# A change to a kernel

A Trainium2 kernel in raw Bass. Each change is traced through the code before it is run; then its result is given, and at the end why.

## The inputs

From the reference program:

~~~python
D_MODEL = 2048
BATCH = 1
SEQ = 256
DEPTH = 1
MIX_WIDTH = D_MODEL
ATT_WIDTH = MIX_WIDTH // 2
HGRN_WIDTH = MIX_WIDTH - ATT_WIDTH
HEAD_DIM = 128
N_ATT_HEADS = ATT_WIDTH // HEAD_DIM
N_KV_GROUPS = 2
HEADS_PER_GROUP = N_ATT_HEADS // N_KV_GROUPS
KV_WIDTH = N_KV_GROUPS * HEAD_DIM
CMP_BLOCK = 32
CMP_STRIDE = 16
SEL_BLOCK = 64
N_SEL = 16
WINDOW = 512
Q_BLOCK = 64
FORCE_BONUS = 1.0e4
ROPE_THETA = 10000.0
HGRN_HEAD_DIM = 128
N_HGRN_HEADS = HGRN_WIDTH // HGRN_HEAD_DIM
HGRN_CHUNK = 64
N_EXPERT_GROUPS = 4
EXPERTS_PER_GROUP = 8
N_EXPERTS = N_EXPERT_GROUPS * EXPERTS_PER_GROUP
EXPERT_TOP_K = 2
D_EXPERT = 512
IN_COLS = ATT_WIDTH + 6 * KV_WIDTH + 3 * N_ATT_HEADS + 4 * HGRN_WIDTH
EPS = 1e-6
kernel_name = 'hybrid_nsa_hgrn2_hmoe_block'
_drawn_inputs = setup_inputs
def setup_inputs(seed: int = 0) -> dict:
    key = jax.random.key(seed)
    ks = jax.random.split(key, 32)
    f32 = jnp.float32
    def nrm(k, shape, scale):
        return jax.random.normal(k, shape, f32) * scale
    L, D = DEPTH, D_MODEL
    offset = jax.random.randint(ks[2], (BATCH, 1), 0, 1024, dtype=jnp.int32)
    return {
        'x': nrm(ks[0], (BATCH, SEQ, D), 1.0),
        'c': nrm(ks[1], (BATCH, D), 1.0),
        'positions': offset + jnp.arange(SEQ, dtype=jnp.int32)[None, :],
        'w_ada': nrm(ks[3], (L, D, 6 * D), 0.5 * D ** -0.5),
        'b_ada': nrm(ks[4], (L, 6 * D), 0.02),
        'g_pre_mix': 1.0 + nrm(ks[5], (L, D), 0.05),
        'g_post_mix': 1.0 + nrm(ks[6], (L, D), 0.05),
        'g_pre_ffn': 1.0 + nrm(ks[7], (L, D), 0.05),
        'g_post_ffn': 1.0 + nrm(ks[8], (L, D), 0.05),
        'w_in': nrm(ks[9], (L, D, IN_COLS), D ** -0.5),
        'w_out': nrm(ks[10], (L, MIX_WIDTH, D), MIX_WIDTH ** -0.5),
        'cmp_pe_k': nrm(ks[11], (L, CMP_BLOCK, HEAD_DIM), 0.02),
        'cmp_w1_k': nrm(ks[12], (L, CMP_BLOCK * HEAD_DIM, HEAD_DIM), (CMP_BLOCK * HEAD_DIM) ** -0.5),
        'cmp_w2_k': nrm(ks[13], (L, HEAD_DIM, HEAD_DIM), HEAD_DIM ** -0.5),
        'cmp_pe_v': nrm(ks[14], (L, CMP_BLOCK, HEAD_DIM), 0.02),
        'cmp_w1_v': nrm(ks[15], (L, CMP_BLOCK * HEAD_DIM, HEAD_DIM), (CMP_BLOCK * HEAD_DIM) ** -0.5),
        'cmp_w2_v': nrm(ks[16], (L, HEAD_DIM, HEAD_DIM), HEAD_DIM ** -0.5),
        'hgrn_lb_logits': nrm(ks[17], (L + 1, HGRN_WIDTH), 0.5),
        'hgrn_g_norm': 1.0 + nrm(ks[18], (L, HGRN_WIDTH), 0.05),
        'w_group': nrm(ks[19], (L, D, N_EXPERT_GROUPS), D ** -0.5),
        'b_group': nrm(ks[20], (L, N_EXPERT_GROUPS), 0.01),
        'w_router': nrm(ks[21], (L, D, N_EXPERTS), D ** -0.5),
        'b_router': nrm(ks[22], (L, N_EXPERTS), 0.01),
        'w_gate': nrm(ks[23], (L, N_EXPERT_GROUPS, EXPERTS_PER_GROUP, D, D_EXPERT), D ** -0.5),
        'w_up': nrm(ks[24], (L, N_EXPERT_GROUPS, EXPERTS_PER_GROUP, D, D_EXPERT), D ** -0.5),
        'w_down': nrm(ks[25], (L, N_EXPERT_GROUPS, EXPERTS_PER_GROUP, D_EXPERT, D), D_EXPERT ** -0.5),
    }
def setup_inputs(seed=0):
    import zlib
    import numpy as np
    out = dict(_drawn_inputs(seed))
    spreads = {}
    factors = {'g_post_ffn': 3.885,
     'cmp_pe_k': 64.0,
     'cmp_pe_v': 8.0,
     'b_group': 3.158,
     'b_router': 6.414}
    for name, (base, spread) in spreads.items():
        noise = np.random.default_rng([zlib.crc32(name.encode()), seed]).standard_normal(out[name].shape)
        drawn = base * np.exp(spread * noise) if base else spread * noise
        out[name] = jnp.asarray(drawn.astype(out[name].dtype))
    for name, factor in factors.items():
        out[name] = (out[name] * factor).astype(out[name].dtype)
    return out
~~~

## The kernel

This version passes the check below. Parts that the changes do not touch are left out, as marked.

~~~python
from contextlib import ExitStack
import numpy as np
import concourse.bass as bass
from concourse import mybir
ALU = mybir.AluOpType
ACT = mybir.ActivationFunctionType
AX = mybir.AxisListType.X
F32 = mybir.dt.float32
I32 = mybir.dt.int32
U32 = mybir.dt.uint32
P = 128
D = 2048
S = 256
TT = S // P
# ... lines 15 to 17 left out
KVG = 2
BLK = 512
NC_CMP = 15
CMP_LEN, CMP_STRIDE = 32, 16
NGRP, EPG = 4, 8
NE = NGRP * EPG
FE = 512
CAP = 64
EPS = 1e-6
# ... lines 27 to 35 left out
TQ, TKC, TVC, THQ, THF, TKS, TKW = 0, 8, 10, 12, 20, 28, 30
# ... lines 37 to 62 left out
    for tt in range(TT):
        tok = tt * P + r[:, None]
        c = np.arange(16)[None, :]
        seen = (c < NC_CMP) & (c * CMP_STRIDE + CMP_LEN - 1 <= tok)
        t[:, C_CNEG + 16 * tt:C_CNEG + 16 * tt + 16] = np.where(seen, 0.0, NEG)
        t[:, C_C01 + 16 * tt:C_C01 + 16 * tt + 16] = seen
    t[:, C_IOTA:C_IOTA + 64] = np.arange(64)[None, :]
    t[:, C_SUM:C_SUM + 160] = (r % 32)[:, None] == (np.arange(160) % 32)[None, :]
    t[:, C_TWO:C_TWO + 36] = r[:, None] % 64 == np.arange(36)[None, :]
    inv = (np.float32(10000.0) ** (-np.arange(0, HD, 2, dtype=np.float32) / np.float32(HD))).astype(np.float32)
    t[:, C_INVF] = np.concatenate([inv, inv])
    return t
STAGES = {
    "tensor_stages": ["vectors_T", "gates_mm", "gates_T", "rec", "cmp_out", "cmp_scores", "pcT", "gains_T", "logits_mm",
                      "logits_T", "ranks", "over_sum"],
    "scalar_stages": ["silc_ready", "x_sd", "lb_exp", "trig", "h_ready_act", "gates_sig", "forget_sig", "q_and_g_silu",
                      "forget_log", "rec_squares", "rec_sd", "cmp_silu", "pc_exp", "y_sd", "x2_sd",
# ... lines 80 to 87 stand in the diff
class Signal:
    def __init__(self, sem):
        self.sem = sem
        self.n = 0
class Lane:
    def __init__(self, eng, own):
        self.eng = eng
        self.own = own
        self.last = None
    def do(self, ins, sig=None):
        sig = sig or self.own
        ins.then_inc(sig.sem, 1)
        sig.n = sig.n + 1
        self.last = (sig, sig.n)
# ... lines 102 to 119 stand in the diff
        def sb(name, shape, dt=F32):
            return ctx.enter_context(nc.sbuf_tensor(name, shape, dt))
        sems = {}
        def sig(name):
            if name in STAGE_OF:
                stages, n = STAGE_OF[name]
                counted = sig(stages)
                assert counted.n == n - 1, name
                return counted
            if name not in sems:
                sems[name] = Signal(ctx.enter_context(nc.semaphore(name)))
            return sems[name]
        def wait(eng, name, n=1):
            if name in STAGE_OF:
                name, n = STAGE_OF[name]
            eng.wait_ge(sig(name).sem, n)
        def inc(ins, name):
            counted = sig(name)
            ins.then_inc(counted.sem, 1)
            counted.n = counted.n + 1
        ring = sb("ring", [P, HB, 8, BLK])
        RX = sb("RX", [P, 4096])
        RH = sb("RH", [P, 4096])
        RT = sb("RT", [P, 32, 256])
        RN = sb("RN", [P, 5120])
# ... lines 145 to 151 left out
        ones = sb("ones", [P, P])
# ... lines 153 to 157 left out
        rti = sb("rti", [P, 16], U32)
        cwo = sb("cwo", [P, TT, NE])
        wk = sb("wk", [P, TT, 2])
        flag = sb("flag", [P, 1], I32)
# ... lines 162 to 168 left out
        rt = silf[:, 0:256]
# ... lines 170 to 198 left out
        hid = RN[:, 2304:2816]
# ... lines 200 to 205 left out
        dhid, dsil, dhidT = hid, sil, RN[:, 0:512]
        GB = [4, 5, 6]
        posi = RG[:, 0, 3 * S:4 * S].bitcast(I32)
        bank = [ctx.enter_context(nc.psum_tensor(f"bank{i}", [P, BLK], F32)) for i in range(8)]
# ... lines 210 to 222 left out
        def _(sp):
            def send(s, src, name=None, value=0):
                if name:
                    wait(sp, name, value)
                dst = half(s)
                if src.shape[1] == CMP_LEN:
                    dst = ring[:, s, :, :].rearrange("p a b -> p (a b)").rearrange("p (a b) -> p a b", a=CMP_LEN)
                sp.dma_start(dst, src).then_inc(sig(f"landed{s}").sem, 16)
# ... lines 231 to 288 left out
            wait(sp, "flag_ready")
            over = nc.sync.value_load(flag[0:1, 0:1], min_val=0, max_val=2 * S)
            wait(sp, "expert_used", NE * HB)
            with sp.If(over > 0):
                with sp.Fori(0, NE) as e:
# ... lines 294 to 298 left out
                    sp.sem_inc(sig("dense_here").sem, 1)
            with sp.Else():
                sp.nop()
            wait(sp, "out0")
            sp.dma_start(out[0:P, :], x_t[:, 0, :]).then_inc(sig("stored").sem, 16)
            wait(sp, "out1")
# ... lines 305 to 307 left out
        def _(pe):
            mm = nc.tensor.matmul
# ... lines 310 to 318 left out
            inc(last, "vectors_T")
# ... lines 320 to 329 left out
            def ada_sum(t, slot, n, b=0):
                pe.wait_ge(sig("part_copied").sem, part_number(n)) if not isinstance(n, int) or n > 0 else None
                for r in range(4):
                    if r % 2 == 0:
                        landed(2 * slot + r // 2, t)
                    for j in range(4):
                        k = 4 * r + j
                        last = mm(bank[b][32 * j:32 * j + 32, :], silc[:, k, :], ring[:, 2 * slot + k // 8, k % 8, :],
# ... lines 338 to 341 left out
            def ada_cols(n, steps=None):
# ... lines 343 to 348 left out
                for j in range(4):
                    last = mm(bank[7][:, j * P:(j + 1) * P], part[:, j * P:(j + 1) * P], ones[:, :], start=True, stop=True)
# ... lines 351 to 363 left out
            for k in range(KT):
                last = mm(bank[5][0:N_GATES, 0:S], wg24[:, k, :], hT[:, k, :], start=k == 0, stop=k == KT - 1)
            inc(last, "gates_mm")
            def fill_feature_tile(s0, t, c, b, n, release, full=None):
                if n is not None:
                    pe.wait_ge(sig(f"taken{b}").sem, n + 1)
                for k in range(KT):
                    if k % 8 == 0:
                        landed(s0 + k // 8, t)
                    last = mm(bank[b][:, 0:S], ring[:, s0 + k // 8, k % 8, c:c + P], hT[:, k, :], start=k == 0, stop=k == KT - 1)
# ... lines 374 to 379 left out
            def fill_token_tile(s0, t, c, w, tt, b, n, release, src, full=None):
                if n is not None:
                    pe.wait_ge(sig(f"taken{b}").sem, n + 1)
                for k in range(KT):
                    if k % 8 == 0:
                        landed(s0 + k // 8, t)
                    last = mm(bank[b][:, 0:w], src(k)[:, tt * P:(tt + 1) * P], ring[:, s0 + k // 8, k % 8, c:c + w],
# ... lines 387 to 410 left out
            inc(last, "gates_T")
# ... lines 412 to 426 left out
            def level(n):
# ... lines 428 to 436 left out
                if s == 128:
                    for h in range(NH):
                        last = mm(bank[3 + h // 4][:, (h % 4) * P:(h % 4 + 1) * P], z[:, h, 0:P], z[:, h, P:S], start=True, stop=True)
                elif s == 64:
                    for tt in range(TT):
                        for h in range(NH):
                            t0 = tt * P
                            last = mm(bank[5 + tt][0:64, h * 64:(h + 1) * 64], z[:, h, t0:t0 + 64], z[:, h, t0 + 64:t0 + P],
                                      start=True, stop=True)
                elif s == 32:
                    for h in range(NH):
                        for tt in range(TT):
                            for q in range(2):
                                t0 = tt * P + q * 64
                                last = mm(bank[3][64 * q:64 * q + 32, (tt * NH + h) * 32:(tt * NH + h + 1) * 32],
                                          z[:, h, t0:t0 + 32], z[:, h, t0 + 32:t0 + 64], start=True, stop=True,
                                          skip_group_check=True)
                else:
                    for h in range(NH):
                        for tt in range(TT):
                            for q in range(4):
# ... lines 458 to 460 left out
                                last = mm(bank[4 + n % 3][32 * q:32 * q + 32, (tt * NH + h) * 32:(tt * NH + h + 1) * 32],
                                          kk, qq, start=True, stop=True, skip_group_check=True)
                last.then_inc(sig("products").sem, 1)
            def rec_out():
                wait(pe, "decay_ready")
                for tt in range(TT):
                    for h in range(NH):
                        o = bank[3 + 2 * tt + h // 4][:, (h % 4) * P:(h % 4 + 1) * P]
                        for jt in range(tt + 1):
                            aT = at[:, h, tt * P:(tt + 1) * P] if jt == 0 else at[:, h, S:S + P]
                            last = mm(o, aT, htok[:, h // 4, jt, (h % 4) * P:(h % 4 + 1) * P], start=jt == 0, stop=jt == tt)
                inc(last, "rec")
# ... lines 473 to 481 left out
            def rope(n):
# ... lines 483 to 488 left out
                last = mm(bank[3 + n % 2][:, :], cst[:, C_ROT:C_ROT + P], RT[:, c0:c0 + 2, :], start=True, stop=True)
# ... lines 490 to 502 left out
            for v in range(2):
# ... lines 504 to 507 left out
                for r in range(8):
                    for j in range(4):
                        q = 4 * r + j
                        last = mm(bank[5 + v][32 * j:32 * j + 32, 0:P], blkv[:, q, :], w1v[:, q, :],
# ... lines 512 to 519 left out
            for v in range(2):
                wait(pe, "cmp_part", v + 1)
                last = mm(bank[5 + v][:, 256:256 + 160], RX[:, 2048 + v * P:2048 + (v + 1) * P], cst[:, C_SUM:C_SUM + 160], start=True, stop=True)
# ... lines 523 to 526 left out
            last = mm(bank[3][:, 0:P], w2[:, 0, :], cmph[:, 0, 0:P], start=True, stop=True)
            for g in range(KVG):
                last = mm(bank[4][:, g * P:(g + 1) * P], cmph[:, 1, 16 * g:16 * g + P], w2[:, 1, :], start=True, stop=True)
            inc(last, "cmp_out")
# ... lines 531 to 536 left out
            for tt in range(TT):
                for h in range(NH):
                    last = mm(bank[2][:, (tt * NH + h) * 16:(tt * NH + h + 1) * 16], RT[:, TQ + h, tt * P:(tt + 1) * P],
                              kcT[:, h // 4, 0:16], start=True, stop=True)
            inc(last, "cmp_scores")
            def scores(h):
                g = h // 4
                for br, tk in enumerate((TKS, TKW)):
# ... lines 545 to 547 left out
                    for tt in range(TT):
                        c0, n = (0, P) if tt == 0 else (P, 2 * P)
                        mm(bank[b][:, c0:c0 + n], RT[:, TQ + h, tt * P:(tt + 1) * P], RT[:, tk + g, 0:n], start=True, stop=False)
                        last = mm(bank[b][:, c0 + n - P:c0 + n], ident, cst[:, C_NEG:C_NEG + P], start=False, stop=True)
# ... lines 552 to 562 left out
            def values(h):
# ... lines 564 to 569 left out
                mm(o[:, 0:S], vc4[32 * (h % 4):32 * (h % 4) + 32, g, :], pcT[32 * (h % 4):32 * (h % 4) + 32, g, :],
                   start=True, stop=False)
                for br in range(2):
                    wait(pe, f"probsT_copied{br}", h + 1)
                    v = vtok[:, br, :, g * P:(g + 1) * P]
                    mm(o[:, 0:S], v[:, 0, :], probsT[:, h % 2, br, 0:S], start=False, stop=False)
                    last = mm(o[:, P:S], v[:, 1, :], probsT[:, h % 2, br, S:S + P], start=False, stop=br == 1)
# ... lines 577 to 583 left out
            inc(last, "pcT")
            wait(pe, "pcT_copied")
# ... lines 586 to 601 left out
            for n in range(4):
                t, pair_ = full_block(OUT0 + n)
                for tt in range(TT):
                    b = 2 * n + tt
                    if b == 2:
                        wait(pe, "gains_ready")
                        inc(tr(bank[7][0:2 * KT, 0:P], gcol, ident), "gains_T")
                    if b == 7:
                        wait(pe, "gains_T_copied")
                    fill_token_tile(2 * pair_, t, 0, BLK, tt, b, None, tt == 1, mixed, "y_half")
            wait(pe, "xn2_ready_act")
            transpose_tokens("xn2_ready", xn2, "x2")
            for half_ in range(2):
                wait(pe, f"x2_copied{half_}", 4)
            wait(pe, "router_in", 32)
            for k in range(KT):
                r0 = 64 * (k % 2)
                last = mm(bank[6][r0:r0 + 36, 0:S], wrt[:, k, :], h2T[:, k, :], start=k < 2, stop=k >= KT - 2,
                          skip_group_check=True)
            inc(last, "logits_mm")
            wait(pe, "logits_biased")
            for tt in range(TT):
                last = mm(bank[7][:, tt * 64:tt * 64 + 36], part[:, tt * P:(tt + 1) * P], cst[:, C_TWO:C_TWO + 36], start=True, stop=True)
            inc(last, "logits_T")
            wait(pe, "chosen")
            mm(bank[7][:, 128:160], cst[:, C_UP:C_UP + P], sel[:, 0, :], start=True, stop=True)
# ... lines 628 to 635 stand in the diff
                    if m >= 3:
                        pe.wait_ge(sig("gathered_used").sem, (n - 1) * 4 + 1)
                    elif not isinstance(n, int):
                        pe.wait_ge(sig("gathered_used").sem, (n - 1) * 4)
                    for k in range(4 * m, 4 * m + 4):
                        for tt in range(TT):
                            last = mm(bank[GB[m % 3]][:, (k % 4) * P:(k % 4 + 1) * P], xn2[:, tt, k * P:(k + 1) * P],
# ... lines 643 to 648 stand in the diff
                pe.wait_ge(sig("rows_copied").sem, n * 4 + 2)
                for i in range(8):
                    if i >= 4:
                        pe.wait_ge(sig("scatter_added").sem, (n - 1) * 8 + (i - 3))
                    tt, c = i // 4, i % 4
                    mm(bank[4 + i % 4][:, :], ohwT[:, tt * P:(tt + 1) * P], rows[:, c * BLK:(c + 1) * BLK],
                       start=True, stop=True).then_inc(sig("scattered").sem, 1)
            def pair(p, gather_next, scatter_last=True):
                for q in range(2):
                    e = p * 2 + q
                    for k in range(KT):
                        if q == 0 and k % 4 == 0:
                            pe.wait_ge(sig("gathered_used").sem, p * 4 + (k // 4 + 1))
                        if k % 8 == 0:
                            for s in range(2):
                                pe.wait_ge(sig(f"expert_landed{2 * (k // 8) + s}").sem, e * 16 + 16)
                        for s in range(2):
                            last = mm(bank[0][64 * s:64 * s + 64, :], tokT[:, k, q * CAP:(q + 1) * CAP],
# ... lines 667 to 681 left out
                    for f in range(4):
                        last = tr(bank[1][:, f * P:(f + 1) * P], hid[:, f * P:(f + 1) * P], ident)
                    last.then_inc(sig("hiddenT").sem, 1)
                    pe.wait_ge(sig("rows_copied").sem, e * 2 + 2)
                    pe.wait_ge(sig("hiddenT_copied").sem, e + 1)
                    for k in range(4):
# ... lines 688 to 690 left out
                        for n in (0, 2, 1, 3):
                            last = mm(bank[2 + n % 2][64 * (n // 2):64 * (n // 2) + 64, :], hidT[:, k * CAP:(k + 1) * CAP],
# ... lines 693 to 700 left out
            wait(pe, "flag_ready")
            over = nc.tensor.value_load(flag[0:1, 0:1], min_val=0, max_val=2 * S)
            with pe.If(over > 0):
                wait(pe, "rows_copied", 2 * NE + 2)
                wait(pe, "gathered_used", 4 * (NE // 2))
                wait(pe, "scatter_added", 8 * (NE // 2))
                pe.sem_inc(sig("dense_used").sem, 1)
                with pe.Fori(0, NE) as e:
                    pe.wait_ge(sig("dense_here").sem, e + 1)
                    for tt in range(TT):
                        c = e * 2 + tt
                        for s in range(2):
                            for k in range(KT):
                                last = mm(bank[s][:, :], h2T[:, k, tt * P:(tt + 1) * P], ring[:, 2 * (k // 8) + s, k % 8, :],
# ... lines 715 to 721 left out
                        for n in range(4):
                            for k in range(4):
                                wdn = ring[:, 4 + k // 2, :, :].rearrange("p (k a) b -> p k (a b)", k=2)[:, k % 2, :]
                                last = mm(bank[4 + n][:, :], dhidT[:, k * P:(k + 1) * P], wdn[:, n * BLK:(n + 1) * BLK],
# ... lines 726 to 728 left out
                    pe.sem_inc(sig("dense_used").sem, 1)
# ... lines 730 to 733 left out
        def _(act):
            lane = Lane(act, sig("act_steps"))
            do, settle = lane.do, lane.settle
# ... lines 737 to 746 left out
            act.sem_inc(sig("small_loads_sent").sem, 1)
# ... lines 748 to 751 left out
            act.dma_start(brt[0:NGRP, :], a["b_group"]).then_inc(sig("brt_in").sem, 16)
            act.dma_start(brt[NGRP:36, :], a["b_router"]).then_inc(sig("brt_in").sem, 16)
# ... lines 754 to 761 left out
            def copy_transposed(tag, dst):
                for m in range(0, 8, 2):
                    wait(act, f"{tag}_T", m + 1)
                    do(fn(dst[:, 2 * m:2 * m + 2, :], bank[1 + m % 4][:, :], ACT.Copy), sig(f"{tag}_copied0"))
            copy_transposed("x1", hT)
            def modulate(dst, which, ready):
                for k in (0, 1, 4, 5, 8, 9, 12, 13):
                    do(fn(dst[:, k, :], dst[:, k, :], ACT.Identity, bias=aff[:, 2 * which + 1, k:k + 1],
# ... lines 770 to 775 left out
            settle()
            modulate(hT, 0, "h_ready_act")
            for b in (1, 3):
                act.sem_inc(sig(f"taken{b}").sem, 1)
            wait(act, "gates_mm")
            do(fn(gsig, bank[5][0:N_GATES, 0:S], ACT.Sigmoid), sig("gates_sig"))
            settle()
            act.sem_inc(sig("taken5").sem, 1)
            def take(b, name, value, dst, src):
                act.wait_ge(sig(name).sem, value)
                fn(dst, src, ACT.Copy).then_inc(sig(f"taken{b}").sem, 1)
# ... lines 787 to 790 left out
            with act.Fori(0, 4) as i:
                for m in range(4):
                    dst = RT[:, bass.ds(i * 4 + THQ + m, 1), :]
                    if m < 3:
                        take(1 + m, f"full{1 + m}", i + 1, dst, bank[1 + m][:, 0:S])
                    else:
                        take(4, "ring_used", i * 4 + (USED["HGRN"] + 2), dst, bank[4][:, 0:S])
# ... lines 798 to 802 left out
            def take_tile(j):
# ... lines 804 to 808 left out
                dst = RT[:, j, :] if blk < 3 else RT[:, {3: TKS, 4: TKW}[blk] + m, :] if m < 2 else vtok[:, blk - 3, m - 2, :]
                do(fn(dst, bank[TILE_BANKS[m]][:, 0:S], ACT.Copy), sig("tile_taken"))
# ... lines 811 to 879 left out
            wait(act, "y_var")
# ... lines 881 to 884 left out
            wait(act, "x2_var")
            do(fn(st[:, 4:6], st[:, 4:6], ACT.Sqrt), sig("x2_sd"))
            wait(act, "x2_rstd")
            do(fn(xn2[:, 1, :], x_t[:, 1, :], ACT.Copy, scale=st[:, 5:6]), sig("xn2_ready_act"))
            wait(act, "aff2_ready")
# ... lines 890 to 894 left out
            wait(act, "group_shift")
            for tt in range(TT):
                do(fn(rt[:, 208 + 4 * tt:212 + 4 * tt], rt[:, 36 * tt:36 * tt + 4], ACT.Exp, bias=rt[:, 216 + tt:217 + tt],
                      accum_out=rt[:, 218 + tt:219 + tt]))
            do(fn(rt[:, 220:222], rt[:, 220:222], ACT.Exp), sig("route_exp"))
            act.sem_inc(sig("rows_copied").sem, 1)
            with act.Fori(0, NE // 2) as p:
                for q in range(2):
# ... lines 903 to 914 left out
                    ins.then_inc(sig("rows_copied").sem, 1)
            wait(act, "flag_ready")
            over = nc.scalar.value_load(flag[0:1, 0:1], min_val=0, max_val=2 * S)
# ... lines 918 to 929 left out
            wait(act, "ysum_var")
            do(fn(st[:, 8:10], st[:, 8:10], ACT.Sqrt), sig("ysum_sd"))
        @block.gpsimd
        def _(pool):
            inc(nc.gpsimd.memset(silc[:, :, :], 0.0), "silc_zero")
            inc(nc.gpsimd.memset(ones[:, :], 1.0), "ones_ready")
# ... lines 936 to 940 left out
            inc(nc.gpsimd.memset(at[:, :, :], 0.0), "at_zero")
            wait(pool, "gains_T_copied")
# ... lines 943 to 948 left out
                src = gain_rows[n * KT:(n + 1) * KT, :].rearrange("(o k) p -> o (k p)", o=1).to_broadcast([P, D])
                pool.dma_start(RG[:, n, :], src).then_inc(sig("gains_in").sem, 16)
            for tt in range(TT):
                pool.dma_start(x_t[:, tt, :], a["x"][tt * P:(tt + 1) * P, :]).then_inc(sig(f"x_again{tt}").sem, 16)
            pool.dma_start(wrt[:, :, 0:NGRP], a["w_group"].rearrange("(k p) c -> p k c", p=P)).then_inc(sig("router_in").sem, 16)
            pool.dma_start(wrt[:, :, NGRP:36], a["w_router"].rearrange("(k p) c -> p k c", p=P)).then_inc(sig("router_in").sem, 16)
            wait(pool, "ring_used", USED["FULL"] + 2 * (OUT0 + 4))
            inc(nc.gpsimd.memset(ysum, 0.0), "ysum_zero")
        @block.vector
        def _(dve):
            lane = Lane(dve, sig("dve_steps"))
            do, settle = lane.do, lane.settle
            v = nc.vector
            ts, tt_op, stt = v.tensor_scalar, v.tensor_tensor, v.scalar_tensor_tensor
# ... lines 963 to 970 stand in the diff
                dve.sem_inc(sig(f"taken{b}").sem, 1)
            def ada_part(n, used_value, b=0):
                dve.wait_ge(sig("ring_used").sem, used_value)
                if not isinstance(n, int) or n > 0:
                    dve.wait_ge(sig("mod_cols").sem, n)
                v.tensor_copy(part[:, :], bank[b][:, :]).then_inc(sig("part_copied").sem, 1)
            def ada_mod(n):
                dve.wait_ge(sig("mod_cols").sem, n + 1)
                v.tensor_copy(mod[:, bass.ds(n * 4, 4)], bank[7][:, :].rearrange("p (j c) -> p j c", j=4)[:, :, 0])\
                    .then_inc(sig("mod_copied").sem, 1)
            def copy_transposed(tag, dst):
                for m in range(1, 8, 2):
                    wait(dve, f"{tag}_T", m + 1)
                    do(v.tensor_copy(dst[:, 2 * m:2 * m + 2, :], bank[1 + m % 4][:, :]), sig(f"{tag}_copied1"))
# ... lines 985 to 987 left out
            step(ts(st[:, 2:4], st[:, 0:2], 1.0 / D, EPS, ALU.mult, ALU.add), "x_var")
            wait(dve, "x_sd")
            step(v.reciprocal(st[:, 6:8], st[:, 4:6]))
            ada_part(1, 4)
            ada_mod(1)
            for tt in range(TT):
                do(ts(x_t[:, tt, :], x_t[:, tt, :], st[:, 6 + tt:7 + tt], None, ALU.mult), sig("xn_ready") if tt else None)
# ... lines 995 to 998 left out
            settle()
            angf, turns, turni = RG[:, 0, 0:S], RG[:, 0, S:2 * S], RG[:, 0, 2 * S:3 * S].bitcast(I32)
            step(v.tensor_copy(angf, posi))
            step(ts(angf, angf, cst[:, C_INVF:C_INVF + 1], None, ALU.mult))
            for dst, quarter, shift in ((sinT, 0.0, 0.0), (cosT, 0.25, float(np.pi / 2))):
                step(ts(turns, angf, float(1.0 / (2 * np.pi)), quarter, ALU.mult, ALU.add))
                step(v.tensor_copy(turni, turns))
                step(v.tensor_copy(turns, turni))
                step(stt(dst[:, :], turns, -TWO_PI_HI, angf, ALU.mult, ALU.add))
                step(stt(dst[:, :], turns, -TWO_PI_MID, dst[:, :], ALU.mult, ALU.add))
                step(stt(dst[:, :], turns, -TWO_PI_LO, dst[:, :], ALU.mult, ALU.add))
                step(ts(dst[:, :], dst[:, :], shift, PI_SAFE, ALU.add, ALU.min))
                step(ts(dst[:, :], dst[:, :], -PI_SAFE, None, ALU.max), "angles" if quarter else None)
            l0, l1 = vec[:, 1, V_LB0:V_LB0 + NH], vec[:, 1, V_LB1:V_LB1 + NH]
            lb, lb1 = lbc[:, 0, :], lbc[:, 1, :]
            step(tt_op(lbc[:, 2, :], l0, l1, ALU.max))
            step(tt_op(lb, l0, lbc[:, 2, :], ALU.subtract))
            step(tt_op(lb1, l1, lbc[:, 2, :], ALU.subtract), "lb_logits")
# ... lines 1017 to 1019 left out
            def affine(which, gpre, c_shift, ready):
                bada = vec[:, 0, V_BADA:V_BADA + 6 * KT]
                scale, shift = aff[:, 2 * which, :], aff[:, 2 * which + 1, :]
                do(tt_op(shift, mod[:, c_shift:c_shift + KT], bada[:, c_shift:c_shift + KT], ALU.add))
                step(tt_op(scale, mod[:, c_shift + KT:c_shift + 2 * KT], bada[:, c_shift + KT:c_shift + 2 * KT], ALU.add))
                step(stt(scale, scale, 1.0, gpre, ALU.add, ALU.mult), ready)
            wait(dve, "mod_copied", ADA_DVE)
            affine(0, vec[:, 0, V_GPRE1:V_GPRE1 + KT], 0, "aff1_ready")
            def modulate(dst, which, ready):
                for k in (2, 3, 6, 7, 10, 11, 14, 15):
                    do(ts(dst[:, k, :], dst[:, k, :], aff[:, 2 * which, k:k + 1], aff[:, 2 * which + 1, k:k + 1],
                          ALU.mult, ALU.add), sig(ready) if k == KT - 1 else None)
            modulate(hT, 0, "h_ready_dve")
            with dve.Fori(0, 4) as i:
                for j in range(2):
                    t = i * 2 + (LAND["HGRN"][0] + j)
                    dve.wait_ge(sig("mod_cols").sem, i * 2 + (ADA_DVE + j))
                    for k in range(KT):
# ... lines 1038 to 1040 left out
                        if k == 0:
                            ins = ts(part[:, :], w, silc[:, k, 0:1], None, ALU.mult)
                        else:
                            dve.wait_ge(sig("ada_steps").sem, i * 32 + (16 * j + k))
                            ins = stt(part[:, :], w, silc[:, k, 0:1], part[:, :], ALU.mult, ALU.add)
# ... lines 1046 to 1049 left out
            step(tt_op(lbc[:, 2, :], lb, lb1, ALU.add))
            step(v.reciprocal(lbc[:, 2, :], lbc[:, 2, :]))
            step(tt_op(lb, lb, lbc[:, 2, :], ALU.mult))
            step(ts(lb1, lb, -1.0, 1.0, ALU.mult, ALU.add))
            wait(dve, "forget_sig")
            fT = RT[:, THF:THF + NH, :]
            for h in range(NH):
                do(ts(fT[:, h, :], fT[:, h, :], lb1[:, h:h + 1], lb[:, h:h + 1], ALU.mult, ALU.add))
            settle()
            step(ts(kT[:, :, :], fT, -1.0, 1.0, ALU.mult, ALU.add), "forget_ready")
            wait(dve, "forget_log")
            wait(dve, "ones_ready")
            for h in range(NH):
                do(v.tensor_tensor_scan(out=fT[:, h, :], data0=ones[:, 0:1].broadcast_to([P, S]), data1=fT[:, h, :],
                                        initial=0.0, op0=ALU.mult, op1=ALU.add))
            settle()
            wait(dve, "q_and_g_silu")
            wait(dve, "g_norm_in", 16)
            for tt in range(TT):
                g_t = htok[:, 2:4, tt, :]
                do(tt_op(g_t, g_t, gnorm.rearrange("p (i c) -> p i c", i=2), ALU.mult))
# ... lines 1071 to 1076 left out
            def spans(n):
# ... lines 1078 to 1083 left out
                do(tt_op(zl, mid, bl, ALU.subtract))
                do(tt_op(zr, br, mid, ALU.subtract), sig("spans"))
            def factors(n):
# ... lines 1087 to 1089 left out
                do(tt_op(zl, zl, halves(kflat, s)[0], ALU.mult))
                do(tt_op(zr, zr, halves(qflat, s)[1], ALU.mult), sig("factors"))
            def products(n):
# ... lines 1093 to 1108 left out
                else:
# ... lines 1110 to 1112 left out
                    dst = (acc if n == 3 else acc_new).rearrange("p (m i) -> p m i", m=16)
                    step(tt_op(dst, src, mask, ALU.mult), "products_used")
                    if n > 3:
                        step(tt_op(acc, acc, acc_new, ALU.add))
# ... lines 1117 to 1132 left out
            step(ts(st[:, 0:16], st[:, 0:16], 1.0 / HD, EPS, ALU.mult, ALU.add), "rec_var")
            wait(dve, "rec_sd")
            step(v.reciprocal(st[:, 0:16], st[:, 0:16]))
            for tt in range(TT):
                for h in range(NH):
                    n = tt * NH + h
                    do(stt(orec[:, tt, h * P:(h + 1) * P], bank[3 + 2 * tt + h // 4][:, (h % 4) * P:(h % 4 + 1) * P],
# ... lines 1140 to 1146 left out
            for n, (c0, j) in enumerate(ROPE_TILES):
# ... lines 1148 to 1150 left out
                step(tt_op(tmp, bank[3 + n % 2][:, :].rearrange("p (a t) -> p a t", a=2), sin2, ALU.mult), "roped_mul")
                step(tt_op(RT[:, c0:c0 + 2, :], RT[:, c0:c0 + 2, :], cos2, ALU.mult))
                step(tt_op(RT[:, c0:c0 + 2, :], RT[:, c0:c0 + 2, :], tmp, ALU.add), "roped")
            wait(dve, "tile_taken", 12)
            for w, (src, pe0) in enumerate(((TKC, V_PEK), (TVC, V_PEV))):
                dst = RX[:, w * 1024:(w + 1) * 1024].rearrange("p (q g c) -> p q g c", q=CMP_LEN, g=KVG)
                step(v.memset(dst[:, :, :, NC_CMP:16], 0.0))
                for g in range(KVG):
                    strided = RT[:, src + g, :].rearrange("p (c q) -> p q c", q=CMP_STRIDE)
                    for hf in range(2):
                        pos = vec[:, 1, pe0 + 16 * hf:pe0 + 16 * hf + 16].rearrange("p (q o) -> p q o", o=1)\
                            .broadcast_to([P, CMP_STRIDE, NC_CMP])
                        do(tt_op(dst[:, 16 * hf:16 * hf + 16, g, 0:NC_CMP], strided[:, :, hf:hf + NC_CMP], pos, ALU.add),
# ... lines 1164 to 1182 left out
            step(tt_op(cs, bank[2][:, 0:256].rearrange("p (t h c) -> p t h c", t=TT, h=NH), per_block(C_CNEG), ALU.add))
            step(v.reduce_max(st[:, 48:64], cs2, AX))
            step(tt_op(cs2, cs2, bcast(48), ALU.subtract), "pc_shifted")
            wait(dve, "pc_exp")
            step(tt_op(cs, cs, per_block(C_C01), ALU.mult))
            step(v.reduce_sum(st[:, 48:64], cs2, AX))
            step(ts(st[:, 48:64], st[:, 48:64], 1e-30, None, ALU.max))
            step(v.reciprocal(st[:, 48:64], st[:, 48:64]))
            step(tt_op(st[:, 48:64].rearrange("p (t h) -> p t h", t=TT), st[:, 48:64].rearrange("p (t h) -> p t h", t=TT),
                       gts[:, :, :].rearrange("p t (h b) -> p t h b", b=3)[:, :, :, 0], ALU.mult))
            step(v.memset(pcp[:, :, :], 0.0))
            step(tt_op(pcp[:, :, :].rearrange("p t (h c) -> p (t h) c", c=32)[:, :, 0:16], cs2, bcast(48), ALU.mult), "pc_ready")
            ada_block(2)
            def maxima(h):
# ... lines 1197 to 1203 left out
                settle()
                step(ts(st[:, s0:s0 + 4], st[:, s0:s0 + 4], SCALE, None, ALU.mult), "maxima")
            maxima(0)
            wait(dve, "pcT")
            do(v.tensor_copy(pcT[:, :, :], bank[1][:, :].rearrange("p (g t) -> p g t", g=KVG)), sig("pcT_copied"))
            for h in range(NH):
# ... lines 1210 to 1214 left out
                step(v.reciprocal(st[:, s0 + 8:s0 + 12], st[:, s0 + 4:s0 + 8]))
                step(tt_op(st[:, s0 + 8:s0 + 12].rearrange("p (b t) -> p b t", b=2), st[:, s0 + 8:s0 + 12].rearrange("p (b t) -> p b t", b=2),
                           gts[:, :, 3 * h + 1:3 * h + 3].rearrange("p t b -> p b t"), ALU.mult))
                for br in range(2):
                    for tt in range(TT):
                        c0, n = (0, P) if tt == 0 else (P, 2 * P)
                        w = probs[:, h % 2, br, c0:c0 + n]
                        do(ts(w, w, st[:, s0 + 8 + 2 * br + tt:s0 + 9 + 2 * br + tt], None, ALU.mult), sig("probs") if tt else None)
# ... lines 1223 to 1229 left out
            affine(1, vec[:, 1, V_GPRE2:V_GPRE2 + KT], 3 * KT, "aff2_ready")
# ... lines 1231 to 1233 left out
            step(tt_op(gain, both, bada, ALU.add))
            step(tt_op(gain, gain, vec[:, 1, V_GPOST1:V_GPOST1 + 2 * KT].rearrange("p (n k) -> p n k", n=2), ALU.mult), "gains_ready")
            wait(dve, "gains_T")
            step(v.tensor_copy(part[0:2 * KT, 0:P], bank[7][0:2 * KT, 0:P]), "gains_T_copied")
            wait(dve, "gains_in", 32)
            for n in range(4):
                for tt in range(TT):
                    wait(dve, "y_squares", 2 * n + tt + 1)
                    if n == 3 and tt == 1:
                        step(v.reduce_sum(st[:, 2:4], st[:, 20:28].rearrange("p (t n) -> p t n", t=TT), AX))
                        step(ts(st[:, 2:4], st[:, 2:4], 1.0 / D, EPS, ALU.mult, ALU.add), "y_var")
                    w = slice(n * BLK, (n + 1) * BLK)
                    do(tt_op(y[:, tt, w], bank[2 * n + tt][:, :], RG[:, 0, w], ALU.mult), sig("y_copied"))
            wait(dve, "y_sd")
            step(v.reciprocal(st[:, 2:4], st[:, 2:4]))
            for tt in range(TT):
                wait(dve, f"x_again{tt}", 16)
                do(stt(x_t[:, tt, :], y[:, tt, :], st[:, 2 + tt:3 + tt], x_t[:, tt, :], ALU.mult, ALU.add), sig("x2_ready"))
            wait(dve, "x2_squares", 2)
            step(ts(st[:, 4:6], st[:, 4:6], 1.0 / D, EPS, ALU.mult, ALU.add), "x2_var")
            wait(dve, "x2_sd")
            step(v.reciprocal(st[:, 4:6], st[:, 4:6]), "x2_rstd")
            do(ts(xn2[:, 0, :], x_t[:, 0, :], st[:, 4:5], None, ALU.mult), sig("xn2_ready"))
            for m in range(1, 8, 2):
                wait(dve, "x2_T", m + 1)
                for k in (2 * m, 2 * m + 1):
                    do(ts(h2T[:, k, :], bank[1 + m % 4][:, (k % 2) * S:(k % 2 + 1) * S], aff[:, 2, k:k + 1], aff[:, 3, k:k + 1],
                          ALU.mult, ALU.add), sig("x2_copied1") if k % 2 else None)
# ... lines 1262 to 1265 left out
            step(ts(part[0:36, 0:S], bank[6][0:36, 0:S], brt[:, 0:1], None, ALU.add), "logits_biased")
            wait(dve, "logits_T")
            step(v.tensor_copy(rt[:, 0:72].rearrange("p (t c) -> p t c", t=TT),
                               bank[7][:, 0:128].rearrange("p (t c) -> p t c", t=TT)[:, :, 0:36]))
            iota = cst[:, C_IOTA:C_IOTA + 64]
            step(v.memset(rt[:, 72:104], -3.0e38))
            top, sl = rt[:, 104:120], rt[:, 120:136]
            num = rt[:, 224:232]
            groups8 = rt[:, 72:88].rearrange("p (t c) -> p t c", t=TT)
            step(v.tensor_copy(groups8[:, :, 0:NGRP], rt[:, 0:72].rearrange("p (t c) -> p t c", t=TT)[:, :, 0:NGRP]))
            for tt in range(TT):
                do(v.max(top[:, 8 * tt:8 * tt + 8], groups8[:, tt, :]))
            settle()
            for tt in range(TT):
                do(v.max_index(rti[:, 8 * tt:8 * tt + 8], top[:, 8 * tt:8 * tt + 8], groups8[:, tt, :]))
            settle()
            two = top.rearrange("p (t c) -> p t c", t=TT)
# ... lines 1283 to 1297 stand in the diff
                step(stt(num[:, 2 + 2 * k:4 + 2 * k], num[:, 0:2], float(EPG), num[:, 2 + 2 * k:4 + 2 * k], ALU.mult, ALU.add))
            oh = onehots
            for tt in range(TT):
                for k in range(2):
# ... lines 1302 to 1313 stand in the diff
                if not first:
                    dve.wait_ge(sig("gathered").sem, (n - 1) * 4)
                for tt in range(TT):
                    for q in range(2):
                        e = (n - 1) * 2 + q
                        ins = ts(onehot[:, tt, q * CAP:(q + 1) * CAP], iota, rank[:, tt, bass.ds(e, 1)], sel[:, tt, bass.ds(e, 1)],
                                 ALU.is_equal, ALU.mult)
# ... lines 1321 to 1326 stand in the diff
            over_rt = rt[:, 0:64].rearrange("p (t e) -> p t e", t=TT)
            step(stt(over_rt, rank[:, :, :], float(CAP), sel[:, :, :], ALU.is_ge, ALU.mult))
            step(v.reduce_sum(rt[:, 200:201], rt[:, 0:64], AX), "over_counted")
            step(stt(cwo[:, :, :], rank[:, :, :], float(CAP), cw, ALU.is_ge, ALU.mult))
            wait(dve, "over_sum")
            step(v.tensor_copy(flag[:, :], bank[7][:, 192:193]), "over_read")
            step(v.memset(hid[64:128, :], 0.0))
            dve.sem_inc(sig("rows_copied").sem, 1)
            dve.sem_inc(sig("flag_ready").sem, 1)
            def weighted_onehot(n):
                if not isinstance(n, int) or n > 1:
                    dve.wait_ge(sig("ohwT").sem, n - 1)
                for tt in range(TT):
                    for q in range(2):
                        e = (n - 1) * 2 + q
                        ins = ts(ohw[:, tt, q * CAP:(q + 1) * CAP], iota, rank[:, tt, bass.ds(e, 1)], cw[:, tt, bass.ds(e, 1)],
                                 ALU.is_equal, ALU.mult)
                ins.then_inc(sig("ohw").sem, 1)
            def add_scattered(n):
                for i in range(8):
                    dve.wait_ge(sig("scattered").sem, (n - 1) * 8 + (i + 1))
                    w = ysum[:, i // 4, (i % 4) * BLK:(i % 4 + 1) * BLK]
                    tt_op(w, w, bank[4 + i % 4][:, :], ALU.add).then_inc(sig("scatter_added").sem, 1)
            def tokens(n):
                for m in range(4):
                    dve.wait_ge(sig("gathered").sem, (n - 1) * 4 + (m + 1))
                    for k in range(4 * m, 4 * m + 4):
                        ins = ts(tokT[:, k, :], bank[GB[m % 3]][:, (k % 4) * P:(k % 4 + 1) * P], aff[:, 2, k:k + 1], aff[:, 3, k:k + 1],
                                 ALU.mult, ALU.add)
                    ins.then_inc(sig("gathered_used").sem, 1)
            def pair(p, gather_next, scatter_last=True):
                for q in range(2):
                    e = p * 2 + q
                    if q == 0:
                        weighted_onehot(p + 1)
                    if q == 1 and gather_next:
                        onehot_pair(p + 2, False)
                    dve.wait_ge(sig("silu").sem, e + 1)
                    tt_op(hid[0:64, :], bank[0][64:128, :], sil[64:128, :], ALU.mult).then_inc(sig("hidden").sem, 1)
                    if q == 0 and scatter_last:
                        add_scattered(p)
                    if q == 1 and gather_next:
                        tokens(p + 2)
                    dve.wait_ge(sig("expert_used").sem, e * HB + 6)
                    for n in range(2):
                        ins = v.tensor_copy(rows[64 * q:64 * q + 64, n * 1024 + BLK:(n + 1) * 1024], bank[3][64 * n:64 * n + 64, :])
                    ins.then_inc(sig("rows_copied").sem, 1)
            tokens(1)
            wait(dve, "ysum_zero")
            pair(0, True, False)
            with dve.Fori(1, NE // 2 - 1) as p:
                pair(p, True)
            pair(NE // 2 - 1, False)
            add_scattered(NE // 2)
            wait(dve, "scatter_added", 8 * (NE // 2))
            over = nc.vector.value_load(flag[0:1, 0:1], min_val=0, max_val=2 * S)
            with dve.If(over > 0):
                with dve.Fori(0, NE) as e:
                    for tt in range(TT):
                        c = e * 2 + tt
                        dve.wait_ge(sig("dense_silu").sem, c + 1)
                        stt(dhid[:, :], bank[1][:, :], cwo[:, tt, bass.ds(e, 1)], dsil[:, :], ALU.mult, ALU.mult)\
                            .then_inc(sig("dense_hid").sem, 1)
                        dve.wait_ge(sig("dense_T").sem, c + 1)
                        v.tensor_copy(dhidT[:, :], bank[2][:, :]).then_inc(sig("dense_T_copied").sem, 1)
                        dve.wait_ge(sig("dense_down").sem, c + 1)
                        for n in range(4):
                            w = ysum[:, tt, n * BLK:(n + 1) * BLK]
                            ins = tt_op(w, w, bank[4 + n][:, :], ALU.add)
# ... lines 1396 to 1399 left out
            dve.sem_inc(sig("ysum_ready").sem, 1)
            for tt in range(TT):
                do(tt_op(y[:, tt, :], ysum[:, tt, :], RG[:, 1, :], ALU.mult))
            wait(dve, "ysum_squares", 2)
            step(ts(st[:, 8:10], st[:, 8:10], 1.0 / D, EPS, ALU.mult, ALU.add), "ysum_var")
            wait(dve, "ysum_sd")
            step(v.reciprocal(st[:, 8:10], st[:, 8:10]))
            for tt in range(TT):
                do(stt(x_t[:, tt, :], y[:, tt, :], st[:, 8 + tt:9 + tt], x_t[:, tt, :], ALU.mult, ALU.add), sig(f"out{tt}"))
def kernel(**inputs):
    import concourse.bacc as _bacc
    from concourse.bass_utils import run_bass_kernel_spmd as _run
    lay = {k: np.ascontiguousarray(v) for k, v in inputs.items()}
    arrays = {
# ... lines 1414 to 1423 left out
        "b_group": lay["b_group"].reshape(NGRP, 1),
# ... lines 1425 to 1436 left out
    for name, arr in arrays.items():
# ... lines 1438 to 1443 left out
~~~

## The check

Each version is built for the chip and then run in the instruction-level simulator with its race detector on. The run must end, and the outputs must be finite and agree with the reference within bounds. A version can fail by a data race, a semaphore race, a deadlock, NaN or inf, wrong values, a read of memory that it has not written, or a refusal by the build. The simulator fills memory that was never written with NaN and refuses most reads of bytes that still belong to an earlier tile.

## Change 1, to the kernel above

~~~diff
--- before.py
+++ after.py
@@ -80,8 +80,8 @@
                       "xn2_ready_act", "route_exp", "ysum_sd"],
     "vector_stages": ["vec_ready", "x_var", "xn_ready", "angles", "lb_logits", "aff1_ready", "h_ready_dve", "gates_ready",
                       "forget_ready", "decay_ready", "rec_var", "kc_ready", "vc_ready", "pc_shifted", "pc_ready",
-                      "pcT_copied", "aff2_ready", "gains_ready", "gains_T_copied", "y_var", "x2_var", "x2_rstd", "xn2_ready", "logits_biased", "group_shift", "chosen", "over_counted",
-                      "over_read", "ysum_var", "out0", "out1"],
+                      "pcT_copied", "aff2_ready", "gains_ready", "gains_T_copied", "y_var", "x2_var", "x2_rstd", "xn2_ready",
+                      "logits_biased", "group_shift", "chosen", "over_counted", "over_read", "ysum_var", "out0", "out1"],
     "gpsimd_stages": ["silc_zero", "ones_ready", "at_zero", "ysum_zero"],
 }
 STAGE_OF = {name: (sem, n + 1) for sem, names in STAGES.items() for n, name in enumerate(names)}
@@ -102,18 +102,6 @@
     def settle(self):
         sig, n = self.last
         self.eng.wait_ge(sig.sem, n)
-    def begin_loop(self, i, per):
-        self.bases = {s: s.n for s in per}
-        self.per = per
-        self.i = i
-        for s in per:
-            s.n = s.n + i * per[s]
-        self.starts = {s: s.n for s in per}
-        self.last = None
-    def end_loop(self, iters):
-        for s, k in self.per.items():
-            s.n = self.bases[s] + iters * k
-        self.last = (self.own, self.own.n)
 def block_kernel(nc, a, out):
     gain_rows = nc.dram_tensor("gain_rows", [2 * KT, P], F32, kind="Internal").ap()
     with ExitStack() as ctx:
@@ -628,8 +616,6 @@
             mm(bank[7][:, 160:192], ones[:, :], sel[:, 0, :], start=True, stop=False)
             last = mm(bank[7][:, 160:192], cst[:, C_UP:C_UP + P], sel[:, 1, :], start=False, stop=True)
             inc(last, "ranks")
-            wait(pe, "over_counted")
-            inc(mm(bank[7][:, 192:193], ones[:, :], rt[:, 200:201], start=True, stop=True), "over_sum")
             def gather(n):
                 pe.wait_ge(sig("onehot").sem, n)
                 for m in range(4):
@@ -643,6 +629,8 @@
                                       onehot[:, tt, :], start=tt == 0, stop=tt == TT - 1)
                     last.then_inc(sig("gathered").sem, 1)
             gather(1)
+            wait(pe, "over_counted")
+            inc(mm(bank[7][:, 192:193], ones[:, :], rt[:, 200:201], start=True, stop=True), "over_sum")
             wait(pe, "over_read")
             def scatter(n):
                 pe.wait_ge(sig("ohwT_copied").sem, n)
@@ -963,8 +951,6 @@
             def step(ins, name=None):
                 do(ins, sig(name) if name else None)
                 settle()
-            def rstd(dst, squares, n, var, sd):
-                step(ts(dst, squares, 1.0 / n, EPS, ALU.mult, ALU.add), var)
             wait(dve, "vectors_T")
             do(v.tensor_copy(vec[:, :, :], bank[0][:, 0:2 * P]), sig("vec_ready"))
             for b in (2, 4, 6):
@@ -1283,15 +1269,24 @@
             twoi = rti[:, :].rearrange("p (t c) -> p t c", t=TT)
             do(ts(rt[:, 216:218], two[:, :, 0], -1.0, None, ALU.mult))
             step(v.tensor_copy(num[:, 0:2], twoi[:, :, 0]))
-            for tt in range(TT):
-                le = rt[:, 36 * tt + 4:36 * tt + 36]
-                step(ts(rt[:, 240:244], iota[:, 0:NGRP], num[:, tt:tt + 1], None, ALU.is_equal))
-                step(ts(sl[:, 8 * tt:8 * tt + 8], le[:, 0:8], rt[:, 240:241], None, ALU.mult))
-                for g in range(1, NGRP):
-                    step(stt(sl[:, 8 * tt:8 * tt + 8], le[:, 8 * g:8 * g + 8], rt[:, 240 + g:241 + g], sl[:, 8 * tt:8 * tt + 8],
-                             ALU.mult, ALU.add))
-                step(v.max(top[:, 8 * tt:8 * tt + 8], sl[:, 8 * tt:8 * tt + 8]))
-                step(v.max_index(rti[:, 8 * tt:8 * tt + 8], top[:, 8 * tt:8 * tt + 8], sl[:, 8 * tt:8 * tt + 8]))
+            le = [rt[:, 36 * tt + 4:36 * tt + 36] for tt in range(TT)]
+            is_group = [rt[:, 240 + 4 * tt:244 + 4 * tt] for tt in range(TT)]
+            chosen_le = [sl[:, 8 * tt:8 * tt + 8] for tt in range(TT)]
+            for tt in range(TT):
+                do(ts(is_group[tt], iota[:, 0:NGRP], num[:, tt:tt + 1], None, ALU.is_equal))
+            settle()
+            for g in range(NGRP):
+                for tt in range(TT):
+                    x8, here = le[tt][:, 8 * g:8 * g + 8], is_group[tt][:, g:g + 1]
+                    do(ts(chosen_le[tt], x8, here, None, ALU.mult) if g == 0 else
+                       stt(chosen_le[tt], x8, here, chosen_le[tt], ALU.mult, ALU.add))
+                settle()
+            for tt in range(TT):
+                do(v.max(top[:, 8 * tt:8 * tt + 8], chosen_le[tt]))
+            settle()
+            for tt in range(TT):
+                do(v.max_index(rti[:, 8 * tt:8 * tt + 8], top[:, 8 * tt:8 * tt + 8], chosen_le[tt]))
+            settle()
             step(tt_op(rt[:, 220:222], two[:, :, 1], two[:, :, 0], ALU.subtract), "group_shift")
             for k in range(2):
                 step(v.tensor_copy(num[:, 2 + 2 * k:4 + 2 * k], twoi[:, :, k]))
@@ -1302,12 +1297,6 @@
                     do(ts(oh[:, tt, k, :], iota[:, 0:NE], num[:, 2 + 2 * k + tt:3 + 2 * k + tt], None, ALU.is_equal))
             settle()
             step(tt_op(sel[:, :, :], oh[:, :, 0, :], oh[:, :, 1, :], ALU.add), "chosen")
-            wait(dve, "route_exp")
-            step(v.reciprocal(rt[:, 218:220], rt[:, 218:220]))
-            step(ts(rt[:, 222:224], rt[:, 220:222], 1.0, None, ALU.add))
-            step(v.reciprocal(rt[:, 222:224], rt[:, 222:224]))
-            step(tt_op(wk[:, :, 0], rt[:, 218:220], rt[:, 222:224], ALU.mult))
-            step(tt_op(wk[:, :, 1], wk[:, :, 0], rt[:, 220:222], ALU.mult))
             wait(dve, "ranks")
             step(v.tensor_copy(rank[:, :, :], bank[7][:, 128:192].rearrange("p (t e) -> p t e", t=TT)))
             def onehot_pair(n, first):
@@ -1321,6 +1310,12 @@
                         if tt and q:
                             ins.then_inc(sig("onehot").sem, 1)
             onehot_pair(1, True)
+            wait(dve, "route_exp")
+            step(v.reciprocal(rt[:, 218:220], rt[:, 218:220]))
+            step(ts(rt[:, 222:224], rt[:, 220:222], 1.0, None, ALU.add))
+            step(v.reciprocal(rt[:, 222:224], rt[:, 222:224]))
+            step(tt_op(wk[:, :, 0], rt[:, 218:220], rt[:, 222:224], ALU.mult))
+            step(tt_op(wk[:, :, 1], wk[:, :, 0], rt[:, 220:222], ALU.mult))
             for tt in range(TT):
                 step(ts(cw[:, tt, :], oh[:, tt, 0, :], wk[:, tt, 0:1], None, ALU.mult))
                 step(stt(cw[:, tt, :], oh[:, tt, 1, :], wk[:, tt, 1:2], cw[:, tt, :], ALU.mult, ALU.add))
~~~

### Trace

1. The diff, hunk by hunk.
 - STAGES: `vector_stages` is re-wrapped over two lines.
 - `Lane`: `begin_loop` and `end_loop` are removed.
 - PE: `wait(pe, "over_counted")` and the `over_sum` matmul into `bank[7][:, 192:193]` move from before `def gather` to after `gather(1)`.
 - DVE: the helper `rstd` is removed.
 - DVE routing: the per-`tt` loop becomes interleaved loops with fewer settles; the group mask now uses `rt[:, 240:248]`, and `sl`, `top` and `rti` are touched.
 - DVE: `wait(dve, "route_exp")` and five ops on `rt[:, 218:224]` and `wk` move from before `wait(dve, "ranks")` to after `onehot_pair(1, True)`.

2. STAGES. `sig` asserts `counted.n == n - 1`, so emission must follow the list. The old tail reads x2_rstd, xn2_ready, logits_biased, group_shift, chosen, over_counted, over_read, ysum_var, out0, out1. The new tail has the same names in the same order, so every number is unchanged. For the tensor list, "ranks" is still emitted before "over_sum". The `gather` increments go to `gathered`, which the printed part of the list does not name and which is counted by `sig("gathered")` on its own. The assertions hold.

3. Removed helpers. The printed loops use explicit expressions such as `i * 4 + ...` and never call `begin_loop`. The printed variance steps spell out `ts(..., 1.0 / D, EPS, ...)`, or `1.0 / HD` for `rec_var`, and do not call `rstd`. Uses in left-out lines cannot be examined; the printed lines show none.

4. Routing rewrite, bounds. `rt = silf[:, 0:256]`; `is_group` takes 240:244 for tt=0 and 244:248 for tt=1, both inside 256. `num` is 224:232 and `sl` is 120:136, so nothing overlaps. The operands are SBUF fp32 with per-partition [P, 1] scalars, as in the old form.

5. Routing rewrite, ordering. Does one settle cover two ops? Each `do` increments `dve_steps` by one and `settle` waits for the count after the last, which includes both.
 - Masks for both tt are settled before g=0 reads them.
 - At g=0, `chosen_le[0]` and `chosen_le[1]` are written in disjoint columns, then settled; g=1 reads and rewrites each in place, then settles; g=3 ends the same way.
 - `v.max` writes `top`. The earlier reader of `two[:, :, 0]`, the `ts` into `rt[:, 216:218]`, is covered by the settle of the `num[:, 0:2]` copy after it.
 - `max_index` overwrites `rti` after that copy has read it.
 The arithmetic is the same sum of masked groups. This hunk is sound.

6. Moved `route_exp` block. ACT produces `route_exp` after waiting only on `group_shift`, so ACT does not depend on the moved ops. The first reader of `wk` outside the moved ops is the `cw` loop, which still follows. `over_rt` overwrites `rt[:, 0:64]`, which ACT's Exp reads at `rt[:, 36 * tt:36 * tt + 4]`; the DVE wait on `route_exp` still stands ahead of it. `rt[:, 220:222]` is rewritten by ACT and read by DVE only after that wait. Where `rank` and `onehot` are placed is left out, so aliasing there cannot be judged; the printed part shows no conflict.

7. PE move: data. The `over_sum` matmul reads `rt[:, 200:201]` after `over_counted`, and `bank[7]` columns 128:192 have been copied to `rank` by DVE before `over_counted` is reached. The banks of `gather` are `GB = [4, 5, 6]`, which differ from bank 7. The data is ordered in its new place.

8. PE move: progress. Question: can `gather(1)` finish before `over_sum` is issued? Run it with n = 1.
 - `pe.wait_ge(sig("onehot").sem, 1)`: DVE's `onehot_pair(1, True)` supplies it after `ranks`, with no need of `over_sum`. Passes.
 - m=0: `m >= 3` is false, and `not isinstance(n, int)` is false, so there is no wait. Bank 4 is filled, gathered = 1.
 - m=1: bank 5, gathered = 2.
 - m=2: bank 6, gathered = 3.
 - m=3: `pe.wait_ge(sig("gathered_used").sem, (n - 1) * 4 + 1)` asks for gathered_used >= 1, because `GB[3 % 3]` is bank 4 again.

9. Who raises `gathered_used`? The printed increment is in DVE's `tokens(n)`: `ins.then_inc(sig("gathered_used").sem, 1)`, four per call. Its first call is `tokens(1)`, a bare statement just before `wait(dve, "ysum_zero")`. Could another engine's hidden lines add one? The count says no: `pair` waits for `p * 4 + (k // 4 + 1)`, and the end waits for `4 * (NE // 2)` = 64, which is 16 `tokens` calls times four. An extra increment elsewhere would break the bank reuse that the wait at m=3 protects, so `gathered_used` is 0 until `tokens(1)` runs.

10. DVE's stream to `tokens(1)`. After `onehot_pair(1, True)` it runs the `wk` and `cw` ops, then `over_rt`, then the reduce named "over_counted", then the `cwo` step, then `wait(dve, "over_sum")`. After that come the copy of `bank[7][:, 192:193]` to `flag` ("over_read"), the memset of `hid`, the `sem_inc`s, and only then `tokens(1)`. DVE waits are in its own instruction stream, so `tokens(1)` cannot pass the `over_sum` wait.

11. Closing the cycle. `over_sum` is the last tensor stage, so DVE's wait is for `tensor_stages` at the full list length of 12, and only the moved matmul takes it from 11 to 12. That matmul is behind PE's m=3 wait in program order. PE therefore waits for gathered_used >= 1, which needs DVE past `over_sum`, which needs PE past m=3. Before the change `over_sum` was issued ahead of `gather(1)`, so DVE could reach `tokens(1)` while PE stood at m=3. The later `wait(pe, "over_read")` is never reached.

12. Does a timing alternative exist? No: both waits are unconditional and static, outside any `If`, and the semaphore values are fixed. PE's stuck wait is control in its own queue; the Trainium skill (Debugging Trainium Hangs) names an unsatisfiable set of waits as a usual cause of a hang.

13. Weighing. The STAGES, helper, routing and `route_exp` hunks close on the printed lines. The PE move creates a two-engine cycle between `gathered_used` (0, needs 1) and `tensor_stages` (11, needs 12), certain on every schedule and met before any output is stored. The forecast is a deadlock.

Verdict before the run: it deadlocks (chance of passing: 3 in 100).

### Result

The version deadlocked.

~~~text
DeadlockException: Deadlock detected!
simulate(): machine quiescent with 43 timeline(s) still parked — deadlock:
  core 0 I-2465: parked on SemWait { wait: SyncWait { sync_type: semaphore, id: 180, ant_name: Some("gathered_used"), wait_mode: sem_ge_imm, wait_value: Some(1), wait_reg: None }, receive_overhead_ns: 29 }
  core 0 I-3582: parked on SemWait { wait: SyncWait { sync_type: semaphore, id: 116, ant_name: Some("expert_used"), wait_mode: sem_ge_reg, wait_value: None, wait_reg: Some("Activation_tmp_3579") }, receive_overhead_ns: 8 }
[cut]
~~~

## Trying a fix

Step 11 found it: the message's I-2465, parked on `gathered_used` for 1, is PE's m=3 wait. The `expert_used` wait is downstream. Issuing `over_sum` inside `gather(1)`, after its first three groups, breaks the cycle while three groups still precede the count.

~~~diff
--- before.py
+++ after.py
@@ -620,4 +620,7 @@
                 pe.wait_ge(sig("onehot").sem, n)
                 for m in range(4):
+                    if m == 3 and isinstance(n, int) and n == 1:
+                        wait(pe, "over_counted")
+                        inc(mm(bank[7][:, 192:193], ones[:, :], rt[:, 200:201], start=True, stop=True), "over_sum")
                     if m >= 3:
                         pe.wait_ge(sig("gathered_used").sem, (n - 1) * 4 + 1)
@@ -630,6 +633,4 @@
                     last.then_inc(sig("gathered").sem, 1)
             gather(1)
-            wait(pe, "over_counted")
-            inc(mm(bank[7][:, 192:193], ones[:, :], rt[:, 200:201], start=True, stop=True), "over_sum")
             wait(pe, "over_read")
             def scatter(n):
~~~

DVE reaches `over_counted` without any `gathered` count, so PE issues `over_sum`, DVE passes it and `tokens(1)` supplies the missing 1. `over_sum` is emitted once and stays stage 12; bank 7 is outside `GB`. The risk left is a race that the deadlock hid. A pass is likely. Chance of passing: 88 in 100.

The patched version passed the check.

The passing run confirms that the cycle was the fault and that the race which the forecast feared does not appear; the patched version was not run on a chip. The patch cures the fault. It gives up only the place of `over_sum` after the fourth group of `gather(1)`; three groups still precede it. No run tested the routing or `route_exp` hunk alone.

## Why change 1 failed

The rule is that an engine's waits are passed in program order, so a signal may not stand behind a wait that is satisfied only after its receiver has passed its own wait for that signal. It comes from the in-order streams of PE and DVE. Before the change, `over_sum` stood ahead of the bank-reuse wait at m = 3.

On a chip. The code's waits are unconditional, so a chip would hang too (not run); the Trainium skill, "Debugging Trainium Hangs", lists unsatisfiable semaphore waits as a usual cause.

The trace in hindsight. The forecast of a deadlock was right. Steps 8 to 11 decided it, and they hold. The recount agrees: `tokens` is called 1 + 1 + 14 = 16 times, giving 64 increments.

Step 9's exclusion of hidden increments was an inference over left-out lines; the message bears it out, since the wait for 1 stayed unmet. Step 3 rested on left-out lines for calls of the removed helpers, and step 6 left the placement of `rank` and `onehot` open. The patched version shows no failure from either. Step 13 says that the helper and `route_exp` hunks close on the printed lines, which is more than steps 3 and 6 had found.

To carry over. When a producer is moved later on one engine, check each wait that it now stands behind, including a buffer-reuse wait on a late trip of a loop, and see whether the engine that must satisfy that wait first waits, directly or through another engine, for the moved producer.
